# A change to a kernel

A Trainium2 kernel in raw Bass. Each change is traced through the code before it is run; then its result is given, and at the end why.

## The inputs

From the reference program:

~~~python
D_MODEL = 1024
BATCH = 1
SEQ = 256
DEPTH = 1
HEAD_DIM = 64
MIX_WIDTH = D_MODEL
FOX_WIDTH = MIX_WIDTH // 2
SB_WIDTH = MIX_WIDTH - FOX_WIDTH
N_FOX_HEADS = FOX_WIDTH // HEAD_DIM
N_SB_HEADS = SB_WIDTH // HEAD_DIM
IN_PROJ_WIDTH = 3 * FOX_WIDTH + 3 * SB_WIDTH + N_FOX_HEADS
Q_BLOCK = 128
N_MEM = 256
N_XATTN_HEADS = 4
XATTN_HEAD_DIM = D_MODEL // N_XATTN_HEADS
N_GROUPS = 4
EXPERTS_PER_GROUP = 4
N_EXPERTS = N_GROUPS * EXPERTS_PER_GROUP
TOP_K_IN_GROUP = 2
D_FF_EXPERT = D_MODEL // 4
EPS = 1e-6
DEPTH_2 = 2
GRID_W = 64
CTX_LEN = 256
F_GROUPS = 4
F_GROUP_DIM = D_MODEL // 16
F_WIDTH = F_GROUPS * F_GROUP_DIM
M_HEADS = 4
M_HEAD_DIM = 3 * D_MODEL // 32
M_WIDTH = M_HEADS * M_HEAD_DIM
M_CHUNK = 64
K_CONV = 5
A_HEADS = 4
A_NOPE = 64
A_ROPE = 32
A_V = 3 * D_MODEL // 32
A_WIDTH = A_HEADS * A_V
Q_LORA = D_MODEL // 4
KV_LORA = D_MODEL // 8
ROPE_THETA = 10000.0
MLP_HIDDEN = 4 * D_MODEL
MIX_WIDTH_2 = F_WIDTH + M_WIDTH + A_WIDTH
_drawn_inputs = setup_inputs
def setup_inputs(seed=0):
    out = dict(first_inputs(seed))
    for name, value in second_inputs(seed + 1).items():
        if name != "x":
            out[name + "_2"] = value
    return out
def setup_inputs(seed=0):
    import zlib
    import numpy as np
    out = dict(_drawn_inputs(seed))
    spreads = {}
    factors = {'norm_fox_out': 2.827,
     'norm_sb_out': 2.868,
     'norm_xattn': 8.0,
     'norm_mem': 8.0,
     'norm_ffn': 3.016,
     'b_router_group': 64.0,
     'b_router_expert': 6.702,
     'norm_final': 2.692,
     'g_norm1_2': 8.0,
     'g_norm2_2': 4.611,
     'g_mlstm_2': 27.814,
     'g_q_norm_2': 8.0,
     'g_kv_norm_2': 8.0}
    for name, (base, spread) in spreads.items():
        noise = np.random.default_rng([zlib.crc32(name.encode()), seed]).standard_normal(out[name].shape)
        drawn = base * np.exp(spread * noise) if base else spread * noise
        out[name] = __import__('jax').numpy.asarray(drawn.astype(out[name].dtype))
    for name, factor in factors.items():
        out[name] = (out[name] * factor).astype(out[name].dtype)
    return out
~~~

## The kernel

This version passes the check below. Parts that the changes do not touch are left out, as marked.

~~~python
from contextlib import ExitStack
import numpy as np
import concourse.bass as bass
from concourse import mybir
F32 = mybir.dt.float32
F32R = mybir.dt.float32r
ALU = mybir.AluOpType
ACT = mybir.ActivationFunctionType
AX_X = mybir.AxisListType.X
P = 128
D = 1024
KT = D // P
# ... lines 13 to 15 left out
HD = 64
# ... lines 17 to 29 left out
CTX, LAT, ALL = slice(0, T), slice(T, 2 * T), slice(0, 2 * T)
# ... lines 31 to 91 left out
_at = 0
for _name, _n in U_STEPS:
    V_AT[_name] = _at
    V_N[_name] = 0 if _name == "xo" else len(_HEAD_STEPS) if _name.startswith("y_") else _n
# ... lines 96 to 102 stand in the diff
    return V_AT[name] + (_HEAD_STEPS.index(step) if name.startswith("y_") else step) + 1
def normed(name):
    if name in V_N:
        return "u_v", V_AT[name] + V_N[name]
# ... lines 107 to 110 left out
UNIT_TURN = 4
N_TURN = 3 * UNIT_TURN
MOE_TURNS = N_UNIT // UNIT_TURN - 1
def moe_pieces():
    order = [("gate", 0), ("up", 0)]
    for n in range(N_UNIT):
        if n + 1 < N_UNIT:
            order += [("gate", n + 1), ("up", n + 1)]
# ... lines 119 to 127 stand in the diff
    MOD_ORDER += [(1, t) for t in range(16 + 16 * _h, 32 + 16 * _h)] + [(1, t) for t in range(8 * _h, 8 * _h + 8)]
UNITS = [("fox", h, None) for h in range(NF)] + [("xat", h, None) for h in range(NX)]
for _l in range(NL):
    if _l == 0:
# ... lines 132 to 136 left out
class Jobs:
    def __init__(self):
        self.first, self.engines, self.counted = {}, [], []
    def add(self, phase, count, engine, counted=True):
        self.first[phase] = len(self.engines)
        self.engines += [engine] * count
        self.counted += [counted] * count
    def number(self, phase, j=0):
        return self.first[phase] + j
    def full(self, n):
        return self.counted[: n + 1].count(True)
# ... lines 148 to 152 left out
JOBS = Jobs()
for _phase, _count, _engine in [("qk", 8, "act"), ("v", 4, "act"), ("xkv", 8, "act"), ("out1", 4, "dve"),
                                ("xq", 4, "act"), ("xo", 4, "dve")]:
    JOBS.add(_phase, _count, _engine)
JOBS.add("moe_y", 4, "dve", False)
for _l in range(NL):
    _w = 2 if _l == 0 else 1
    for _phase, _count, _engine in [("mqk", 8, "act"), ("mv", 4, "act"), ("mo", 4, "act"), ("cq", 2, "act"),
# ... lines 161 to 165 left out
        JOBS.add(f"{_phase}_{_l}", _count, _engine, _phase != "mlstm")
def build(nc, w_stream, mod_stream, c_rows, ml_dram, gate_dram, table_in, small_in, x_in, mem_in, ctx_in, out):
    with ExitStack() as stack:
        sems = {}
        def S(name):
            if name not in sems:
                sems[name] = stack.enter_context(nc.semaphore(name))
            return sems[name]
        base = (nc.sbuf_base + 31) // 32 * 32
        top = [0]
        def at(name, shape, off, dtype=F32):
            n = int(np.prod(shape[1:]))
            return nc.alloc_sbuf_tensor_at(name, list(shape), dtype, offset=base + 4 * off)
# ... lines 179 to 189 left out
        uv = at("uv", [P, KT, 2 * T], ul_at)
# ... lines 191 to 201 left out
        modv = at("modv", [P, 192], take(192))
        gmod = at("gmod", [P, 2 * NL, 16], take(64))
        macc = at("macc", [P, 2 * UNIT_TURN], take(16))
# ... lines 205 to 219 left out
        spent = at("spent", [P, 4, T], w0 + 12288)
# ... lines 221 to 254 left out
        rows = [rows_buf[32 * d:32 * d + MH] for d in range(2)]
        pair = [stack.enter_context(nc.psum_tensor(f"pair{i}", [P, 1024], F32)) for i in range(4)]
        bank = [pair[i // 2][:, 512 * (i % 2):512 * (i % 2) + 512] for i in range(8)]
        uh_f32 = at("uh_f32", [P, KT, 2 * T], uh_at)
        late_slot = [at("mod_w0", [P, 1024], lw_at), at("mod_w1", [P, 1024], sq_at + 2048)]
# ... lines 260 to 265 stand in the diff
        def ltab(name):
            a, n = LCOL[name]
            return lw[:, a:a + n]
        ident, ones = tab("ident"), tab("ones")
        row_ident = [ident[32 * d:32 * d + MH, 32 * d:32 * d + MH] for d in range(2)]
        m_ge = tab("m_ge").rearrange("p (k t) -> p k t", k=2)
        rt_bank = bank[JOBS.number("moe_y", 3) % 4]
        gate_bank = bank[JOBS.number("moe_y", 2) % 4]
# ... lines 274 to 297 left out
        def full(eng, phase, j=0):
            n = JOBS.number(phase, j)
            eng.wait_ge(S("job_full"), JOBS.full(n))
            return bank[n % 4]
        def emptied(ins, engine):
            ins.then_inc(S(f"job_emptied_{engine}"), 1)
        def wait_emptied(eng, phase, j):
            sem, count = JOBS.emptied(JOBS.number(phase, j))
# ... lines 306 to 308 left out
        def mlb(l, i):
            return JOBS.number(f"mlstm_{l}", i) % 4
# ... lines 311 to 357 left out
        def _(pool):
# ... lines 359 to 362 left out
            pool.dma_start(c_rows, c_work[:, 0, :]).then_inc(S("c_out"), 16)
            pool.wait_ge(S("c_out"), 16)
            def gate_loads():
                pool.wait_ge(S("gate_rows"), 1)
                pool.dma_start(gate_dram, logit_rows[0:NE, :]).then_inc(S("gate_out"), 16)
                pool.wait_ge(S("gate_out"), 16)
# ... lines 369 to 392 stand in the diff
                cols = lin_cols(l)
                pool.dma_start(rb(l, h, k, cols), ml_dram[l, :, h, cols].rearrange("(o d) t -> o d t", o=1)
                               .to_broadcast([P, 2, cols.stop - cols.start])).then_inc(S(f"rb_in{h}_{k}"), 16)
            for l in range(NL):
# ... lines 397 to 404 left out
                pool.wait_ge(S("job_full"), JOBS.full(JOBS.number(f"va_{l}", 3)))
# ... lines 406 to 417 left out
                for j in range(2):
                    pool.wait_ge(S("u_l"), U_AT[f"y_{l}"] + MH + j + 1)
                    for q in range(4):
                        for dst, src in ((uh, yfh), (ul, yfl)):
                            pool.tensor_copy(dst[MD:P, 4 * j + q, cols],
# ... lines 423 to 429 stand in the diff
        def _(act):
            ch = Chain(act, "act_step")
            hi_at = [0]
            def hi_part(s, landed, used):
# ... lines 434 to 446 left out
            def square(name, t, src, p, n, after=True):
                if t == 0 and name not in LOOPED:
                    dst = sq[0:p, 3, 0:n]
                else:
                    dst = sq[0:p, t % 2, 0:n]
                    if t >= 3:
                        act.wait_ge(S("norm_add"), ADD_AT[name] + t - 2)
                if len(src.shape) == 3:
                    dst = dst.rearrange("p (a t) -> p a t", a=src.shape[1])
                act.activation(dst, src, ACT.Square).then_inc(S("norm_sq"), 1)
            def root(name, p, n, width, dst=None, eps=None):
# ... lines 458 to 462 left out
                dst = rstd[0:p, 0:n] if dst is None else dst
                ch.link(act.activation(dst, norm_bank(name)[0:p, 0:n], ACT.Ln,
                                       bias=tab("eps")[0:p] if eps is None else eps, scale=1.0 / width))
                act.activation(dst, dst, ACT.Exp, scale=-0.5).then_inc(S("norm_rstd"), 1)
# ... lines 467 to 475 left out
            def round_tiles(name, cols, steps=8):
                for k in range(steps):
                    j = k + (4 if name == "sb" else 0)
                    round_u(name, k, [(uh[:, j, cols], uv[:, j, cols], None)])
# ... lines 480 to 482 left out
            def softmax(i):
# ... lines 484 to 486 left out
                for k, c in enumerate(sm_parts(i)):
                    last = act.activation(prob[i % 2][:, c], bank[4 + i % 2][:, c],
                                          ACT.Exp, bias=smv(i, 0, k), accum_out=smv(i, 2, k))
# ... lines 490 to 496 left out
            def log1p_rows(src, dst, sem_in, count, sem_out):
                act.wait_ge(S(sem_in), count)
                ch.link(act.activation(dst, src, ACT.Abs))
                ch.link(act.activation(dst, dst, ACT.Exp, scale=-1.0))
                act.activation(dst, dst, ACT.Ln, bias=1.0).then_inc(S(sem_out), 1)
# ... lines 502 to 509 left out
            act.activation(c_work[:, 0, :], tab("c16", 16), ACT.Exp, scale=-1.0).then_inc(S("c_exp"), 1)
            for s in range(8):
                split(S_QK + 2 * s + 1 + AHEAD)
                b = full(act, "qk", s)
                scale = HD ** -0.5 if s in (0, 1, 4, 5) else 1.0
                emptied(act.activation(qk[:, 2 * s:2 * s + 2, :], b[:, :].rearrange("p (a t) -> p a t", a=2), ACT.Copy,
                                       scale=scale), "act")
# ... lines 517 to 523 left out
            for s in range(4):
# ... lines 525 to 527 left out
                b = full(act, "v", s)
                emptied(act.activation(v1[:, :, s * T:(s + 1) * T], b[:, :].rearrange("p (a t) -> p a t", a=2),
                                       ACT.Copy), "act")
            for i in range(NF + 1):
                if i < NF:
# ... lines 533 to 535 left out
                    dst = kx[:, 2 * i:2 * i + 2, :] if i < 4 else vx[:, :, (i - 4) * T:(i - 3) * T]
# ... lines 537 to 573 left out
            for s in range(4):
                split(S_XQ + 2 * s + 1 + AHEAD)
                b = full(act, "xq", s)
                emptied(act.activation(qx[:, 2 * s:2 * s + 2, :], b[:, :].rearrange("p (a t) -> p a t", a=2), ACT.Copy,
                                       scale=256 ** -0.5), "act")
# ... lines 579 to 597 left out
            for b in range(TB):
                act.activation(rt[:, b, 24:28], rt[:, b, 0:4], ACT.Exp, bias=rt[:, b, 20:21],
                               accum_out=rt[:, b, 21:22])
# ... lines 601 to 613 left out
            def moe_unit(i, k):
# ... lines 615 to 617 left out
                act.wait_ge(S("moe_gate"), i * UNIT_TURN + (a + 1))
# ... lines 619 to 621 left out
                act.wait_ge(S("moe_v"), i * UNIT_TURN + (a + 1))
# ... lines 623 to 636 left out
            def weighted_square(t):
                wait_emptied(act, "moe_y", t)
                dst = sq[:, t % 2 if t else 3, :]
                if t >= 3:
                    act.wait_ge(S("norm_add"), ADD_AT["n1_0"] + t - 2)
                for j in range(2):
                    last = act.activation(dst[:, j * T:(j + 1) * T], res[:, 2 * t + j, LAT], ACT.Square,
                                          scale=gsum[:, 2 * t + j:2 * t + j + 1])
# ... lines 645 to 657 left out
            def round_mod(l, k2):
                first = l * 48 + (0 if k2 == 0 else 24)
# ... lines 660 to 668 left out
            for l in range(NL):
# ... lines 670 to 751 left out
                units = range(UNIT0["mctx0"], UNIT0["mlat1"]) if l == 0 else range(UNIT0["mlat1"], len(UNITS))
# ... lines 753 to 767 left out
                def head_squares(h):
                    act.wait_ge(S("ml_sum"), l * MH + h + 1)
                    for q in qts:
                        last = act.activation(sq[:, 4, q * MD:(q + 1) * MD], hq[:, q, :], ACT.Square,
                                              accum_out=hvar[:, q:q + 1])
# ... lines 773 to 795 left out
                act.wait_ge(S("sm_out"), units.stop)
# ... lines 797 to 821 left out
                for half, name in enumerate("ab"):
# ... lines 823 to 826 left out
                    with act.Fori(0, MC // 4) as i:
                        for j in range(4):
                            split_turn(i, 4, pu, j + AHEAD, j + AHEAD)
                            act.wait_ge(S("job_full"), i * 4 + (f0 + j))
# ... lines 831 to 845 left out
                    else:
# ... lines 847 to 849 left out
                        def down_squares(i, fixed=None):
                            for j in range(2):
# ... lines 852 to 854 left out
                                src = res[:, bass.ds(i * 2 + j, 1), c] if fixed is None else res[:, 2 * fixed + j, c]
                                if fixed is None:
                                    src = src.rearrange("p a b -> p (a b)")
                                act.activation(sq[:, j, 0:n], src, ACT.Square).then_inc(S("norm_sq"), 1)
# ... lines 859 to 868 left out
        def _(pe):
# ... lines 870 to 876 left out
            def claim(phase, j=0):
                n = JOBS.number(phase, j)
                if n >= 4:
                    sem, count = JOBS.emptied(n - 4)
# ... lines 881 to 899 left out
            def finish(ins):
                ins.then_inc(S("job_full"), 1)
# ... lines 902 to 1045 left out
            pe.wait_ge(S("fox_c"), 3)
# ... lines 1047 to 1164 left out
            def down(i, a, p, final=False):
                pe.wait_ge(S("moe_lo"), i * UNIT_TURN + (a + 2))
# ... lines 1167 to 1181 left out
            for l in range(NL):
# ... lines 1183 to 1194 left out
                if l == 0:
                    outs = [(lambda: bank[4], P, "ml_g_full"), (lambda: claim("mqk_0", 0)[0:MD, :], MD, "job_full"),
                            (lambda: claim("mqk_0", 1)[0:MD, :], MD, "job_full")]
# ... lines 1198 to 1220 left out
                else:
                    b = [claim(f"mqk_{l}", j) for j in range(2)]
                    together(f"n1_{l}", p0 - 1, [(bank[4][:, :], P, ALL, True, "ml_g_full"),
                                                 (b[0][0:MD, 0:n], MD, cols, True, "job_full"),
                                                 (b[1][0:MD, 0:n], MD, cols, True, "job_full")])
# ... lines 1226 to 1266 left out
                for h in range(MH + 1):
# ... lines 1268 to 1270 left out
                    src = qa[:, h, LAT] if h < MH else kr[:, LAT]
                    finish(mm(b[0:MD, 0:T], tab("rot", MD), src, start=True, stop=True))
# ... lines 1273 to 1296 left out
                            last = mm(b[:, 0:T], fa[:, ft, nb, P:2 * P], sn[:, nb, :], start=False, stop=(nb == 1))
                        finish(last)
                pe.wait_ge(S("mla_keys"), l + 1)
                wait_emptied(pe, f"va_{l}", 3)
                units = range(UNIT0["mctx0"], UNIT0["mlat1"]) if l == 0 else range(UNIT0["mlat1"], len(UNITS))
# ... lines 1302 to 1308 stand in the diff
                    if i >= units.start + 2:
                        weighted(i - 2)
                pe.wait_ge(S("sm_out"), units.stop)
                pe.wait_ge(S("conv_done"), 8 * l + 8)
                def keys(h, kb):
# ... lines 1314 to 1355 left out
                early = [bank[JOBS.number(f"out_{l}", m) % 4] for m in range(2)]
# ... lines 1357 to 1375 left out
                for half, name in enumerate("ab"):
                    pu = p0 + N_IN2 + N_OUT2 + half * 32
                    b0 = JOBS.number(f"up{name}_{l}")
                    e_dve, e_act = JOBS.emptied(b0 - 1)[1], JOBS.emptied(b0)[1]
                    if half == 0:
                        together(f"n2_{l}", pu, [(claim(f"upa_{l}", j)[:, 0:n], P, cols, True, "job_full")
# ... lines 1382 to 1387 left out
                    with pe.Fori(1 if half == 0 else 0, MC // 4) as i:
                        for j in range(4):
# ... lines 1390 to 1395 left out
                            last.then_inc(S("job_full"), 1)
                    pd = pu + MC
                    b0 = JOBS.number(f"dn{name}_{l}")
                    e_dve, e_act = JOBS.emptied(b0)[1], JOBS.emptied(b0 - 1)[1]
                    ready = 2 + MC * (2 * l + half)
                    pe.wait_ge(S("hid_lo"), ready + MC // 2)
                    with pe.Fori(0, 4) as i:
                        for m in range(2):
                            pe.wait_ge(S("job_emptied_dve"), i * 2 + (e_dve - 2 + m))
                            for part in range(2):
                                parts_turn(i, 4, pd + 2 * m + part)
                                for k in range(8):
                                    if part and m == 0 and k in (0, 4, 6, 7):
                                        pe.wait_ge(S("hid_lo"), ready + MC // 2 + {0: 4, 4: 6, 6: 7, 7: 8}[k])
                                    last = prod(bank[(b0 + m) % 4][:, 0:n],
                                                pd + 2 * m + part, k, hh[:, part * 8 + k, 0:n],
                                                hl[:, part * 8 + k, 0:n], part + k == 0, part == 1 and k == 7)
                            last.then_inc(S("job_full"), 1)
            norm("fin2", P, T)
        @block.vector
        def _(dve):
# ... lines 1417 to 1429 left out
            def add_square(name, t, p, n):
# ... lines 1431 to 1435 left out
                tt(sq[0:p, 3, 0:n], sq[0:p, 3, 0:n], sq[0:p, t % 2, 0:n], ALU.add).then_inc(S("norm_add"), 1)
# ... lines 1437 to 1439 left out
            def rest(name, i, parts):
                dve.wait_ge(S("u_h"), U_AT[name] + i + 1)
                for lo, v, hi, shift in parts:
                    if shift is None:
                        last = tt(lo, v, hi.bitcast(F32), ALU.subtract)
                    else:
                        last = stt(lo, v, shift, hi.bitcast(F32), ALU.add, ALU.subtract)
                last.then_inc(S("u_l"), 1)
            def norm(name, steps):
                dve.wait_ge(S("norm_rstd"), NORM[name] + 1)
                done = []
                for i, (parts, lows) in enumerate(steps):
                    for o, src, g, r in parts:
                        last = stt(o, src, g, r, ALU.mult, ALU.mult)
# ... lines 1454 to 1460 left out
            def norm_tiles(name, src, gain, cols, scols, first=0, k=KT):
                g = tab(gain)
                steps = []
                for j in range(k):
                    t = first + j
                    steps.append(([(uv[:, t, cols], src[:, t, scols], g[:, j:j + 1], rstd[:, 0:T])],
                                  [(ul[:, t, cols], uv[:, t, cols], uh[:, t, cols], None)]))
# ... lines 1468 to 1489 left out
            def out_of(i):
# ... lines 1491 to 1495 left out
                elif kind == "xat":
                    last = dve.tensor_copy(uv[:, 2 * h:2 * h + 2, LAT],
# ... lines 1498 to 1508 left out
            ch.link(ts(cw, cw, 1.0, None, ALU.add))
# ... lines 1510 to 1512 left out
            def dot(l, k, which, out, spent_to):
                dve.tensor_tensor_reduce(out=spent_to, in0=mod_w[l][k], in1=mod_c[l][which], scale=1.0, scalar=0.0,
                                         op0=ALU.mult, op1=ALU.add, accum_out=out)
            def mod_last(l, k, which, out):
                return dve.tensor_tensor_reduce(out=mod_w[l][k], in0=mod_w[l][k], in1=mod_c[l][which], scale=1.0,
                                                scalar=0.0, op0=ALU.mult, op1=ALU.add, accum_out=out)
            def mod_tiles(n, spent_to):
                for _ in range(n):
                    g = mod_at[0]
                    k = g % 2
# ... lines 1523 to 1530 stand in the diff
                if s == 0:
                    add_squares("mem", 512)
                if s == 4:
                    norm_tiles("mem", res, "g_mem", CTX, CTX)
            split(S_V + AHEAD)
            dve.wait_ge(S("fox_f_full"), 1)
            ts(crow[:, 0, :], bank[6][0:NF, 0:T], tab("b_forget", NF), None, ALU.add).then_inc(S("fox_f"), 1)
# ... lines 1538 to 1540 left out
            ch.link(dve.tensor_tensor_scan(out=crow[:, 3, :], data0=crow[:, 2, :], data1=crow[:, 2, :],
                                           initial=0.0, op0=ALU.add, op1=ALU.bypass))
# ... lines 1543 to 1545 left out
            dve.tensor_copy(crow_r[:, :, T:T + P], crow_r[:, :, 0:P].bitcast(F32)).then_inc(S("fox_c"), 1)
            dve.tensor_copy(ident_r[:, :], ident).then_inc(S("fox_c"), 1)
            for c in range(4):
                mask = tab("m_le")[:, 0:P] if c < 2 else m_ge[:, 0, 0:P]
                last = dve.tensor_copy(spin[:, tri(c)], mask)
            last.then_inc(S("fox_c"), 1)
            split(S_V + 7 + AHEAD)
            for i in range(NF + 2):
                if i < NF:
# ... lines 1555 to 1560 stand in the diff
                if h < NF:
                    t, logs = sbt[h % 2][:, 0, 0:3 * P], sb_logs[h % 3]
                    dve.wait_ge(S("sb_ln"), h + 1)
                    if h >= 3:
                        dve.wait_ge(S("sb_t"), h - 2)
                    stt(logs, sb_bank(h)[:, 0:3 * P], 0.0, t, ALU.max, ALU.add).then_inc(S("sb_softplus"), 1)
# ... lines 1567 to 1577 left out
                if h in MOD_SB:
                    mod_tiles(1, pair[0][:, :].rearrange("p (a b) -> p a b", a=4))
                if h == 6:
                    dve.wait_ge(S("norm_rstd"), NORM["fox"] + 1)
                    g = tab("g_fox")
                    for j in range(4):
                        stt(uv[:, j, LAT], heads[:, j, :], g[:, j:j + 1], rstd[:, 0:T], ALU.mult,
                            ALU.mult).then_inc(S("u_v"), 1)
            add_squares("sb", 512)
            for j in range(4):
                rest("fox", j, [(ul[:, j, LAT], uv[:, j, LAT], uh[:, j, LAT], None)])
            g = tab("g_sb")
            norm("sb", [([(uv[:, 4 + j, LAT], heads[:, 4 + j, :], g[:, j:j + 1], rstd[:, 0:T])],
                         [(ul[:, 4 + j, LAT], uv[:, 4 + j, LAT], uh[:, 4 + j, LAT], None)]) for j in range(4)])
            def add_to_res(phase, name, first, mods):
                for s in range(4):
                    split(first + 2 * s + 1 + AHEAD - (s == 3))
                    b = full(dve, phase, s)
                    r = res[:, 2 * s:2 * s + 2, LAT]
                    emptied(tt(r, b[:, :].rearrange("p (a t) -> p a t", a=2), r, ALU.add), "dve")
                    if s < mods - 1:
                        mod_tiles(1, spent[:, :, :])
# ... lines 1600 to 1602 left out
                split(first + 7 + AHEAD)
                mod_tiles(1, spent[:, :, :])
            add_to_res("out1", "xattn", S_OUT, MOD_OUT)
            norm_tiles("xattn", res, "g_xattn", LAT, LAT)
            for s in range(4):
                split(S_XQ + 2 * s + 1 + AHEAD)
                if s < MOD_XQ:
                    mod_tiles(1, spent[:, :, :])
            a = UNIT0["xat"]
            for i in range(NX + 3):
# ... lines 1613 to 1615 left out
                if i == 1:
                    mod_tiles(MOD_XAT, spent[:, :, :])
                if 2 <= i < NX + 2:
                    out_of(a + i - 2)
                if i >= 3:
                    j = 2 * (i - 3)
                    rest("xo", i - 3, [(ul[:, j:j + 2, LAT], uv[:, j:j + 2, LAT], uh[:, j:j + 2, LAT], None)])
            add_to_res("xo", "ffn", S_XO, MOD_XO)
# ... lines 1624 to 1635 left out
            def first_of(dst, src, most):
                ch.link(tt(tmp, src, over(most), ALU.is_ge))
                ch.link(tt(tmp, tmp, w4, ALU.mult))
                ch.link(dve.tensor_reduce(top, tmp, AX_X, ALU.max))
                ch.link(tt(dst, tmp, over(top), ALU.is_equal))
# ... lines 1641 to 1651 left out
            ch.link(dve.tensor_reduce(in_g, picked.rearrange("p b (g j) -> p b j g", g=4), AX_X, ALU.add))
            ch.link(dve.tensor_reduce(m1, in_g, AX_X, ALU.max))
            first_of(oh1, in_g, m1)
            ch.link(stt(in_g, oh1, BIG, in_g, ALU.mult, ALU.add))
# ... lines 1656 to 1659 left out
            ch.link(stt(wa, e2, 1.0, total, ALU.add, ALU.mult))
# ... lines 1661 to 1664 left out
            ch.link(tt(tmp, tmp, tmp2, ALU.add))
# ... lines 1666 to 1669 left out
            dve.wait_ge(S("mod_used"), MOD_MOE)
            ch.link(tt(modv[:, 0:32], modv[:, 0:32], tab("b_mod")[:, 0:32], ALU.add))
            ch.link(stt(gmod[:, 0, :], modv[:, 16:32], 1.0, tab("g1_0"), ALU.add, ALU.mult))
# ... lines 1673 to 1676 left out
            dve.memset(modv[:, 2 * N_MOD:4 * N_MOD], 0.0).then_inc(S("macc_out"), 1)
            split(S_MOE + 4)
            def moe_unit(i, k, mods=True):
# ... lines 1680 to 1684 left out
                dve.wait_ge(S("moe_silu"), i * UNIT_TURN + (a + 1))
# ... lines 1686 to 1689 left out
                dve.wait_ge(S("moe_up"), i * UNIT_TURN + (a + 1))
                dve.wait_ge(S("moe_eg"), i * UNIT_TURN + (a + 1))
# ... lines 1692 to 1694 left out
                dve.wait_ge(S("moe_hi"), i * UNIT_TURN + (a + 1))
# ... lines 1696 to 1700 left out
            def mod_sum(i, k, which):
                g = MOD_MOE + k
                if which:
                    dve.wait_ge(S(f"mod_in{g % 2}"), i * (8 * UNIT_TURN) + 16 * (g // 2 + 1))
                    dve.wait_ge(S("mod_used"), i * UNIT_TURN + g)
                    if k == 0:
                        dve.wait_ge(S("macc_out"), i + 1)
                    dot(0, g % 2, 1, macc[:, 2 * k + 1:2 * k + 2], spent[:, :, :])
                else:
                    mod_last(0, g % 2, 0, macc[:, 2 * k:2 * k + 1]).then_inc(S("mod_used"), 1)
            def mod_keep(i):
                dve.wait_ge(S("mod_used"), i * UNIT_TURN + (MOD_MOE + UNIT_TURN))
                dve.tensor_copy(modv[:, bass.ds(i * (2 * UNIT_TURN) + 2 * MOD_MOE, 2 * UNIT_TURN)],
# ... lines 1714 to 1723 stand in the diff
                moe_unit(MOE_TURNS, k)
            dve.wait_ge(S("mod_used"), N_MOD)
            dve.tensor_copy(modv[:, 2 * N_MOD - 4:2 * N_MOD], macc[:, 0:4]).then_inc(S("macc_out"), 1)
            moe_unit(MOE_TURNS, 2, mods=False)
# ... lines 1728 to 1730 left out
            def ctx_tile(k):
                stt(uv[:, k, CTX], res[:, k, CTX], gmod[:, 0, 2 * k + 1:2 * k + 2], rstd[:, T:2 * T], ALU.mult,
                    ALU.mult).then_inc(S("u_v"), 1)
            def ctx_rest(k):
                rest("c1_0", k, [(ul[:, k, CTX], uv[:, k, CTX], uh[:, k, CTX], modv[:, 2 * k + 1:2 * k + 2])])
# ... lines 1736 to 1742 left out
            for s in range(4):
                dve.wait_ge(S("moe_down"), s + 1)
                b = bank[JOBS.number("moe_y", s) % 4]
                r = res[:, 2 * s:2 * s + 2, LAT]
                emptied(tt(r, b[:, :].rearrange("p (a t) -> p a t", a=2), r, ALU.add), "dve")
# ... lines 1748 to 1759 left out
            def mod_bias(l):
                m0 = 32 if l == 0 else 0
                m = modv[:, 2 * N_MOD * l + m0:2 * N_MOD * (l + 1)]
                ch.link(tt(m, m, tab("b_mod")[:, 2 * N_MOD * l + m0:2 * N_MOD * (l + 1)], ALU.add))
                for k2 in range(2 * l == 0, 2):
                    c = 2 * (l * 48 + 8 + 24 * k2)
                    ch.link(stt(gmod[:, 2 * l + k2, :], modv[:, c:c + 16], 1.0, tab(f"g{k2 + 1}_{l}"),
                                ALU.add, ALU.mult))
            def norm_mod(l, k2):
                g = gmod[:, 2 * l + k2, :]
                first = l * 48 + (0 if k2 == 0 else 24)
                off = 0 if (k2 == 0 or l == 0) else T
                steps = []
                for k in range(KT):
                    vals, lows = [], []
                    for which, cols in ((0, LAT), (1, CTX)):
                        if which and (off or k2 == 0 and l == 0):
                            continue
                        if k2 == 0 and l == 0:
                            vals.append((uv[:, k, cols], res[:, k, cols], gcomb[:, k:k + 1], rstd[:, 0:T]))
                        else:
                            vals.append((uv[:, k, cols], res[:, k, cols], g[:, 2 * k + which:2 * k + which + 1],
                                         rstd[:, cols.start - off:cols.stop - off]))
                        c = 2 * (first + k) + which
                        lows.append((ul[:, k, cols], uv[:, k, cols], uh[:, k, cols], modv[:, c:c + 1]))
                    steps.append((vals, lows))
                norm(f"n{k2 + 1}_{l}", steps)
            for l in range(NL):
# ... lines 1788 to 1793 left out
                def gate_bias(d):
                    dve.wait_ge(S("ml_g_full"), l + 1)
                    ri, rf = slice(32 * d, 32 * d + MH), slice(64 + 32 * d, 64 + 32 * d + MH)
                    ts(rows[d][:, 0, :], bank[4][ri, :], bg[ri, :], None, ALU.add)
                    ts(rows[d][:, 1, :], bank[4][rf, :], bg[rf, :], None, ALU.add).then_inc(S("ml_f"), 1)
# ... lines 1799 to 1802 left out
                def gate_rows(d):
# ... lines 1804 to 1810 left out
                    def scan(dst, src, op):
                        for r, goes_on in runs:
                            init = rr[:, dst, 0:1] if goes_on else 0.0
                            ch.link(dve.tensor_tensor_scan(out=rr[:, dst, r], data0=rr[:, src, r],
                                                           data1=rr[:, src, r], initial=init, op0=op,
                                                           op1=ALU.bypass))
                    scan(2, 1, ALU.add)
                    ch.link(tt(rr[:, 0, :], rr[:, 0, :], rr[:, 2, :], ALU.subtract))
                    scan(3, 0, ALU.max)
                    ch.link(tt(rr[:, 4, :], rr[:, 2, :], rr[:, 3, :], ALU.add))
# ... lines 1821 to 1868 left out
                dve.wait_ge(S("job_emptied_dve"), JOBS.emptied(JOBS.number(f"rot_{l}", MH))[1])
# ... lines 1870 to 1872 left out
                units = range(UNIT0["mctx0"], UNIT0["mlat1"]) if l == 0 else range(UNIT0["mlat1"], len(UNITS))
                for i in range(units.start, units.stop + 2):
                    if i < units.stop:
                        neg_max(i)
                        divide(i)
                    if i >= units.start + 2:
                        out_of(i - 2)
                dve.wait_ge(S("sm_out"), units.stop)
# ... lines 1881 to 1888 left out
                def args(h, kb):
# ... lines 1890 to 1893 left out
                    for d in range(2):
# ... lines 1895 to 1899 left out
                        tt(a, a, masks[d][:, kb % 2, w], ALU.add).then_inc(S("ml_arg"), 1)
# ... lines 1901 to 1910 left out
                def head_quot(h):
# ... lines 1912 to 1921 left out
                    first = hden[:, 0, q0:4].rearrange("p (q o) -> p q o", o=1).to_broadcast([P, nq, MD])
                    ch.link(tt(hq[:, q0:4, :], sums[:, 0, q0:4, 0:MD], first, ALU.mult))
                    for q in range(q0, 4):
                        last = stt(hq[:, q, :], sums[:, 1, q, 0:MD], hden[:, 1, q:q + 1], hq[:, q, :], ALU.mult, ALU.add)
# ... lines 1926 to 1951 left out
                def gated(l, m, b, chunk):
                    for which, cc in ((1, CTX), (0, LAT)):
                        if l and which:
                            continue
                        c = 2 * (l * 48 + 8 * chunk + m) + which
                        src = b[:, cc] if l == 0 else b[:, 0:T]
                        last = stt(res[:, m, cc], src, modv[:, c:c + 1], res[:, m, cc], ALU.mult, ALU.add)
                    return last
                for m in range(KT):
                    split(p0 + N_IN2 + min(m, KT - 2) + AHEAD)
                    b = full(dve, f"out_{l}", m)
# ... lines 1963 to 1972 left out
                for half, name in enumerate("ab"):
                    pu = p0 + N_IN2 + N_OUT2 + half * 32
                    h0 = (2 * l + half) * MC
                    split(pu + AHEAD - 1)
                    g0 = N_MOD + 24 * half
                    kept = MOE_TURNS + 2 + 8 * half
# ... lines 1979 to 1985 stand in the diff
                        mod_last(1, j % 2, 0, macc[:, j:j + 1]).then_inc(S("mod_used"), 1)
                    def late_one_keep(i):
                        dve.wait_ge(S("mod_used"), i * 4 + (g0 + 4))
                        dve.tensor_copy(modv[:, bass.ds(i * 8 + (2 * N_MOD + 32 + 32 * half), 8)]
                                        .rearrange("p (a b) -> p a b", b=2)[:, :, 0:1],
                                        macc[:, 0:4].rearrange("p (a b) -> p a b", b=1)).then_inc(S("macc_out"), 1)
                    def late_two(i, j):
                        g = g0 + 16 + j
                        dve.wait_ge(S(f"mod_in{j}"), i * 16 + 16 * (g // 2 + 1))
                        dve.wait_ge(S("mod_used"), i * 2 + g)
                        if j == 0:
                            dve.wait_ge(S("macc_out"), i + (kept + 4))
                        dot(1, j, 1, macc[:, 2 * j + 1:2 * j + 2], pair[2][:, :])
                        mod_last(1, j, 0, macc[:, 2 * j:2 * j + 1]).then_inc(S("mod_used"), 1)
                    def late_two_keep(i):
                        dve.wait_ge(S("mod_used"), i * 2 + (g0 + 18))
                        dve.tensor_copy(modv[:, bass.ds(i * 4 + (2 * N_MOD + 16 * half), 4)],
# ... lines 2003 to 2018 left out
                    b0, f0 = JOBS.number(f"dn{name}_{l}"), JOBS.full(JOBS.number(f"dn{name}_{l}"))
# ... lines 2020 to 2023 left out
                    def down_turn(i, fixed=None):
                        for j in range(2):
                            dve.wait_ge(S("job_full"), i * 2 + (f0 + j))
                            for which, cc in ((1, CTX), (0, LAT)):
                                if l and which:
                                    continue
                                c = 2 * (l * 48 + 40 + j) + which
                                b = bank[(b0 + j) % 4]
                                src = b[:, cc] if l == 0 else b[:, 0:T]
                                if fixed is None:
                                    r = res[:, bass.ds(i * 2 + j, 1), cc].rearrange("p a b -> p (a b)")
                                    gate = modv[:, bass.ds(i * 4 + c, 1)]
                                else:
                                    r = res[:, 2 * fixed + j, cc]
                                    gate = modv[:, 4 * fixed + c:4 * fixed + c + 1]
                                last = stt(r, src, gate, r, ALU.mult, ALU.add)
# ... lines 2040 to 2044 left out
                        if nxt:
                            for j in range(2):
                                dve.wait_ge(S("norm_sq"), i * 2 + (SQ_AT[nxt] + j + 1))
                                dve.wait_ge(S("norm_add"), i * 2 + (ADD_AT[nxt] + j))
                                tt(sq[:, 3, 0:n], sq[:, 3, 0:n], sq[:, j, 0:n], ALU.add).then_inc(S("norm_add"), 1)
# ... lines 2050 to 2066 left out
def pack(inputs):
# ... lines 2068 to 2075 left out
    def moving(w, c0, c1, k, width):
        out = []
        for c in range(c0, c1, width):
            for g in range(KT // k):
                t = np.zeros((P, PIECE), np.float32)
                part = w[g * k * P:(g + 1) * k * P, c:c + width].reshape(k, P, width).transpose(1, 0, 2)
                t[:, 0:k * width] = part.reshape(P, k * width)
                out.append(t)
        return out
    def placed(groups):
        t = np.zeros((P, KT, P), np.float32)
        for c, w in groups:
            t[:, :, c:c + w.shape[1]] = w.reshape(KT, P, -1).transpose(1, 0, 2)
# ... lines 2089 to 2193 left out
def kernel(**inputs):
# ... lines 2195 to 2200 left out
    c_rows = nc.dram_tensor("c_rows", (16, P), F32).ap()
# ... lines 2202 to 2207 left out
~~~

## The check

Each version is built for the chip and then run in the instruction-level simulator with its race detector on. The run must end, and the outputs must be finite and agree with the reference within bounds. A version can fail by a data race, a semaphore race, a deadlock, NaN or inf, wrong values, a read of memory that it has not written, or a refusal by the build. The simulator fills memory that was never written with NaN and refuses most reads of bytes that still belong to an earlier tile.

## Change 1, to the kernel above

~~~diff
--- before.py
+++ after.py
@@ -96,7 +96,7 @@
     _at += V_N[_name]
 SPIN = {"mix": (0, 19, 6), "sb": (0, 6, 6), "xattn": (6, 8, 6), "ffn": (6, 8, 6),
         "n2_0": (7, 17, 5), "n1_1": (18, 17, 6), "n2_1": (5, 8, 5),
-        "cq_0": (0, 4, 6), "ckv_0": (4, 6, 6), "cq_1": (0, 6, 6), "ckv_1": (6, 6, 6)}
+        "cq_0": (0, 4, 6), "ckv_0": (4, 6, 6)}
 TAIL_SPIN = (6, 8)
 OUT_NORMS = [_name for _name, _, _ in NORM_LIST if _name not in V_N and _name not in ("fin1", "ctx")]
 def value_count(name, step):
@@ -119,9 +119,10 @@
         order.append(("down", n))
     return order
 N_MOD = 48
-MOD_SB = range(1, 7)
+MOD_FOX = range(1, 7)
+MOD_SB = range(0)
 MOD_OUT, MOD_XQ, MOD_XAT, MOD_XO = 4, 4, 1, 3
-MOD_MOE = len(MOD_SB) + MOD_OUT + MOD_XQ + MOD_XAT + MOD_XO
+MOD_MOE = len(MOD_FOX) + len(MOD_SB) + MOD_OUT + MOD_XQ + MOD_XAT + MOD_XO
 assert MOD_MOE + N_UNIT - 2 == N_MOD
 MOD_ORDER = [(0, t) for t in range(N_MOD)]
 for _h in range(2):
@@ -260,6 +261,10 @@
         late_c = at("mod_c", [P, 2, 1024], rows_at + 512)
         mod_w = [[uh_f32[:, 4 * k:4 * k + 4, CTX] for k in range(2)], [late_slot[k][:, :] for k in range(2)]]
         mod_c = [[uv[:, 4 * k:4 * k + 4, CTX] for k in range(2)], [late_c[:, k, :] for k in range(2)]]
+        fox_w = [uh_f32[:, 4 * k:4 * k + 4, LAT] for k in range(2)]
+        fox_c = [uv[:, 4 * k:4 * k + 4, LAT] for k in range(2)]
+        def mod_buffers(g):
+            return (fox_w[g % 2], fox_c) if g < len(MOD_FOX) else (mod_w[0][g % 2], mod_c[0])
         def tab(name, rows=P):
             a, n = COL[name]
             return table[0:rows, a:a + n]
@@ -369,24 +374,30 @@
                 for k, e in enumerate((slice(2, 8), slice(8, NE))):
                     pool.dma_start(gates[:, e, :], gate_dram[e, :].rearrange("(o e) t -> o e t", o=1)
                                    .to_broadcast([P, e.stop - e.start, T])).then_inc(S(f"gate_in{k}"), 16)
-            def mod_loads(l):
-                c_all = c_rows.rearrange("(o r) k -> o (r k)", o=1)
+            c_all = c_rows.rearrange("(o r) k -> o (r k)", o=1)
+            def load_c(dst):
                 for k in range(2):
                     src = c_all[:, k * 1024:(k + 1) * 1024].to_broadcast([P, 1024])
-                    if l == 0:
+                    if len(dst[k].shape) == 3:
                         src = src.rearrange("p (a b) -> p a b", a=4)
-                    pool.dma_start(mod_c[l][k], src).then_inc(S("mod_c_in"), 16)
-                for g in range(l * N_MOD, (l + 1) * N_MOD):
-                    if g == MOD_MOE + 2:
-                        gate_loads()
-                    if g >= l * N_MOD + 2:
-                        pool.wait_ge(S("mod_used"), g - 1)
-                    src = mod_stream[g]
-                    if l == 0:
-                        src = src.rearrange("p (a b) -> p a b", a=4)
-                    pool.dma_start(mod_w[l][g % 2], src).then_inc(S(f"mod_in{g % 2}"), 16)
+                    pool.dma_start(dst[k], src).then_inc(S("mod_c_in"), 16)
+            def load_w(dst, g, first):
+                if g >= first + 2:
+                    pool.wait_ge(S("mod_used"), g - 1)
+                src = mod_stream[g]
+                if len(dst.shape) == 3:
+                    src = src.rearrange("p (a b) -> p a b", a=4)
+                pool.dma_start(dst, src).then_inc(S(f"mod_in{g % 2}"), 16)
+            pool.wait_ge(S("job_full"), JOBS.full(JOBS.number("v", 3)))
+            load_c(fox_c)
+            for g in range(len(MOD_FOX)):
+                load_w(fox_w[g % 2], g, 0)
             pool.wait_ge(S("job_full"), JOBS.full(JOBS.number("xkv", 7)))
-            mod_loads(0)
+            load_c(mod_c[0])
+            for g in range(len(MOD_FOX), N_MOD):
+                if g == MOD_MOE + 2:
+                    gate_loads()
+                load_w(mod_w[0][g % 2], g, len(MOD_FOX))
             def row_load(l, h, k):
                 if l == 0 and h == 3:
                     pool.wait_ge(S("ml_e"), 8)
@@ -423,7 +434,9 @@
                                              src[32 * q:32 * q + 32, j, cols]).then_inc(S("y_moved"), 1)
                 if l + 1 < NL:
                     pool.wait_ge(S("job_full"), JOBS.full(JOBS.number(f"out_{l}", 0)))
-                    mod_loads(l + 1)
+                    load_c(mod_c[l + 1])
+                    for g in range((l + 1) * N_MOD, (l + 2) * N_MOD):
+                        load_w(mod_w[l + 1][g % 2], g, (l + 1) * N_MOD)
                     pool.wait_ge(S("mod_used"), (l + 2) * N_MOD)
                     pool.dma_start(lw[:, :], small_in[l + 1]).then_inc(S(f"lw_in{l + 1}"), 16)
         @block.scalar
@@ -1302,7 +1315,7 @@
                 for i in range(units.start, units.stop + 2):
                     if i < units.stop:
                         scores(i)
-                    if i == units.start + 1:
+                    if l == 0 and i == units.start + 1:
                         turn_over(7, 6)
                     if units.start < i <= units.stop:
                         transposes(i - 1)
@@ -1523,8 +1536,14 @@
                     dve.wait_ge(S(f"mod_in{k}"), 16 * (g // 2 + 1))
                     if g:
                         dve.wait_ge(S("mod_used"), g)
-                    dot(0, k, 1, modv[:, 2 * g + 1:2 * g + 2], spent_to)
-                    mod_last(0, k, 0, modv[:, 2 * g:2 * g + 1]).then_inc(S("mod_used"), 1)
+                    if g in (0, len(MOD_FOX)):
+                        dve.wait_ge(S("mod_c_in"), 64 if g else 32)
+                    w, c = mod_buffers(g)
+                    for which in (1, 0):
+                        last = dve.tensor_tensor_reduce(out=w if which == 0 else spent_to, in0=w, in1=c[which], scale=1.0,
+                                                        scalar=0.0, op0=ALU.mult, op1=ALU.add,
+                                                        accum_out=modv[:, 2 * g + which:2 * g + which + 1])
+                    last.then_inc(S("mod_used"), 1)
                     mod_at[0] += 1
             for s in range(8):
                 split(S_QK + 2 * s + 1 + AHEAD)
@@ -1555,6 +1574,8 @@
                     neg_max(i)
                     divide(i)
                     split(S_XKV + 2 * i + 1 + AHEAD)
+                if i in MOD_FOX:
+                    mod_tiles(1, spent[:, :, :])
                 if i >= 2:
                     out_of(i - 2)
             for h in range(NF + 3):
@@ -1714,10 +1735,11 @@
                                 macc[:, :]).then_inc(S("macc_out"), 1)
             dve.wait_ge(S("gate_first"), 1)
             moe_unit(0, -1)
-            for k in range(2):
-                dve.wait_ge(S(f"gate_in{k}"), 16)
             with dve.Fori(0, MOE_TURNS) as i:
                 for k in range(UNIT_TURN):
+                    if k == UNIT_TURN - 1:
+                        for part in range(2):
+                            dve.wait_ge(S(f"gate_in{part}"), 16)
                     moe_unit(i, k)
                 mod_keep(i)
             for k in range(2):
@@ -1979,7 +2001,7 @@
                     def late_one(i, j):
                         g = g0 + j
                         if half == 0 and j == 0:
-                            dve.wait_ge(S("mod_c_in"), 64)
+                            dve.wait_ge(S("mod_c_in"), 96)
                         dve.wait_ge(S(f"mod_in{j % 2}"), i * 32 + 16 * (g // 2 + 1))
                         if j == 0:
                             dve.wait_ge(S("macc_out"), i + kept)
~~~

### Trace

1. The hunks in order.
- SPIN loses "cq_1" and "ckv_1".
- MOD_FOX = range(1,7) takes six tiles from MOD_SB, and MOD_MOE counts both.
- fox_w and fox_c are new views of uh_f32 and uv, columns LAT. mod_buffers(g) picks them for g < 6.
- The pool's mod_loads becomes load_c and load_w. Tiles 0..5 are loaded after job v 3, and tiles 6..47 after xkv 7. Semaphores: mod_c_in, mod_in0, mod_in1, mod_used.
- Layer 1 loads use the same helpers.
- turn_over(7, 6) runs for l == 0 only.
- mod_tiles waits on mod_c_in at g = 0 and g = 6, and issues its reduces inline.
- The fox loop on VectorE gets mod_tiles(1, spent) for i = 1..6.
- The gate_in waits move to k == 3 inside the Fori.
- late_one waits for 96 instead of 64.

2. Counts. MOD_MOE = 6 + 0 + 4 + 4 + 1 + 3 = 18, the old value. The assertion needs 18 + N_UNIT - 2 = 48, so N_UNIT is still 32. mod_at runs 0..5 in fox, then 6..17 in the later phases. `if h in MOD_SB` with range(0) is never true. The counts close.

3. mod_c_in. Each load_c adds 32: fox 32, layer 0 64, layer 1 96. Can increments of the second load_c help meet the wait for 32? The load of tile 5 waits mod_used >= 4, which follows tile 0 and its wait, and the second load_c is issued later. Closed. The wait for 64 at g = 6 precedes the layer 1 loads, which follow job out_0. late_one's 96 is the full total. Closed.

4. LAT memory. Are uh and uv LAT free when fox_c and fox_w land? `pool.wait_ge(S("job_full"), JOBS.full(JOBS.number("v", 3)))` counts 8 + 4 = 12 jobs, the last readers shown of the mix columns. Matmuls complete in program order by the Trainium skill's TensorE page. ACT's rounding and VectorE's subtraction precede those matmuls. The forget-gate matmul's place is left out, but VectorE waits fox_f_full before later work.

5. Later LAT writers. `stt(uv[:, j, LAT], heads...)` comes at h == 6, after VectorE's six reads of fox_c. ACT's write of uh LAT waits for a u_v increment that follows VectorE's tile 5. out_of for "xat" writes uv LAT later still. The second load_c targets CTX, as before. No overlap is found.

6. In-place reduce. The order `for which in (1, 0)` first writes spent and reads w, then overwrites w and increments mod_used. Both inputs are [P,4,T] views of 1024 elements. Pool reloads the same slot only after mod_used >= g - 1: tile 2 waits 1 and tile 5 waits 4. That closes reuse within the six.

7. The spent buffer. It sits at w0 + 12288 and is now written during fox, whereas the old SB tiles wrote pair[0]. The layout around it and its other users at that time are left out, so overlap with a live fox tile stays undecided. PSUM pair[0] could not serve here, since xkv jobs use banks 0..3.

8. Handover between the two groups, by hand. load_w(dst, g, first) waits only for `g >= first + 2`.
- Tile 3 is the second load on mod_in1 (32). Tile 4 brings mod_in0 to 48 and waits mod_used >= 3.
- Tile 5 brings mod_in1 to 48 and waits mod_used >= 4.
- Tile 6 has first = 6, so it has no mod_used wait. It increments mod_in0 from 48 to 64.
- Tile 7 has no mod_used wait either, and increments mod_in1 from 48 to 64.
- Tile 8 waits mod_used >= 7.
In the old code tile 7 waited mod_used >= 6, so its increments followed VectorE's wait for tile 5. Can tile 7's increments now help meet `dve.wait_ge(S(f"mod_in{k}"), 16 * (g // 2 + 1))` for g = 5, which is 48? Only if nothing else orders them.

9. The only remaining gate is job_full of xkv 7. VectorE takes tile 5 at i = 6, after neg_max(6), divide(6) and split(S_XKV + 13 + AHEAD). Job xkv 7 needs pieces up to S_XKV + 15. With AHEAD at least 2, that i = 6 split already covers them, before tile 5. TensorE's scores(7) use bank 5, which needs softmax(5) and so only neg_max(5). Transposes of 6 need divide(6), also ahead of tile 5. Only a need for neg_max(7) or out_of(4) before xkv 7 would pass tile 5. The TensorE fox loop is left out, so that dependence is not shown. If xkv 7 follows scores(7) directly, none exists.

10. Does issue order on the pool queue help? Tile 5 is issued before the CTX rows and tile 7. The Trainium skill's DMA page says that engines finish independently, and that two DMAs in flight on one semaphore can meet a wait before the earlier one has landed. Pool does not observe mod_in1 between the two, so program order alone does not close it. Tile 4 against tile 6 is similar: VectorE takes tile 4 at i = 5, nearer to being ordered, since out_of(3) follows it and may gate weighted work.

11. Data side. Tiles 6 and 7 go to mod_w[0] in CTX, not the fox slots, so the missing wait exposes no buffer overwrite. It exposes the semaphore. Layer 1's first two tiles (48, 49) also skip the wait, but the gate is job out_0, reached after `dve.wait_ge(S("mod_used"), N_MOD)`. That one closes.

12. Gates. DVE handles moe_unit(0, -1) as unit 0, and k = 0, 1, 2 as units 1, 2, 3. With 32 units over 16 experts these are experts 0 and 1, covered by gate_first. k = 3 is unit 4, expert 2, and the wait for gates 2:8 now stands before it. Could that deadlock? Pool loads tile 19 after mod_used >= 18, met before the loop, then runs gate_loads before tile 20. VectorE needs only tiles 18 and 19 up to k = 1. At k = 2 tile 20 may be needed, and pool supplies it after the gates, which wait only gate_rows and Pool's own gate_out. No cycle. Later trips pass the wait at once.

13. SPIN and turn_over. Removing filler matmuls changes timing only where each lookup is guarded. The lookup lines are left out, so a missing key cannot be shown. With l == 1 the turn_over call is skipped, and no printed increment goes with it.

14. Weighing. Memory reuse closes by the v 3 gate and the mod_used waits. The gate move closes by the expert numbering. The weak place is the pair 5/7 on mod_in1 (and perhaps 4/6 on mod_in0): the wait for 48 can be met by increments of a later DMA unless the unseen TensorE order links xkv 7 to tile 5. The forecast is a semaphore race, with real uncertainty from the omitted loop.

Verdict before the run: it fails with a semaphore race (chance of passing: 42 in 100).

### Result

The version failed with a semaphore race.

~~~text
SemaphoreRace: Pool (I-207) increments semaphore 123:mod_in1 from 48 to 64 and is not ordered after DVE (I-9918)'s wait for it >= 48, which can be met by Pool (I-202) (incremented it to 48) and also by this update: on hardware the wait may pass after either.
~~~

## Trying a fix

Step 8, weighed again in step 14, found it: Pool (I-207), tile 7's load, takes mod_in1 from 48 to 64, unordered after DVE (I-9918)'s wait for tile 5. Tile 7 needs its mod_used wait back, which first = 0 supplies, and which gives tile 6 its wait back too.

~~~diff
--- before.py
+++ after.py
@@ -398,5 +398,5 @@
                 if g == MOD_MOE + 2:
                     gate_loads()
-                load_w(mod_w[0][g % 2], g, len(MOD_FOX))
+                load_w(mod_w[0][g % 2], g, 0)
             def row_load(l, h, k):
                 if l == 0 and h == 3:
~~~

Tile 6 now waits for mod_used >= 5 and tile 7 for >= 6, so each increment follows VectorE's wait for the tile two earlier. VectorE reaches those counts at i = 5 and i = 6 with tiles already loaded, so no cycle is expected. All totals stay. The remaining risk is a second fault that the race hid: the bytes of spent during the fox loop, or the moved gate waits. Passing is likelier than not. Chance of passing: 84 in 100.

The patched version passed the check.

The pass confirms that the restored waits remove the race (the patched version was not run on a chip). The patch cures the fault: tiles 6 and 7 are issued only after VectorE has used tiles 4 and 5. It gives up the chance to load tile 7 into its CTX buffer earlier. The run does not show whether tile 6 alone needed its wait, nor does it test `spent` or the moved gate waits alone.

## Why change 1 failed

A `>=` wait for a DMA's increment, as here, is safe from another DMA's increment that it did not count only if that increment is ordered after the wait or after the increments that it counted. The message applies this rule. Before the change, `if g >= l * N_MOD + 2:` gave tile 7 the wait for mod_used >= 6. A chip could reduce a partly stale tile 5 if tile 7 is in flight before tile 5 has landed (not run).

The trace in hindsight. The forecast before the first run was right, and by the real cause. Step 8 decided it and holds: it finds the missing wait and the shared semaphore.

Step 9 rested on the left-out TensorE loop and on an unprinted AHEAD. The result settles that doubt: the gate on xkv 7 does not order tile 7 after VectorE's wait. The doubt of steps 10 and 14 about tiles 4 and 6 on mod_in0 is not named by the message, which names only mod_in1; the patched version makes tile 6 wait for mod_used >= 5. The doubt of step 7 about `spent` is not named by the message, and the patched version, which still writes `spent` in the fox loop, met no failure from it.

To carry over. When a DMA stream with alternating semaphores is split into two groups with different buffers, check that the increments of the second group's first loads are ordered after the consumer's waits for the last loads of the first group, or after the increments that those waits count: fresh buffers remove the overwrite but not the shared count.
